# A change to a kernel

A Trainium2 kernel in raw Bass. Each change is traced through the code before it is run; then its result is given, and at the end why.

## The inputs

From the reference program:

~~~python
D_MODEL = 1024
BATCH = 1
SEQ = 2048
DEPTH = 1
DEC_BATCH = 1
DEC_SEQ = 32
PAST_LEN = 4096
CHUNK = 64
Q_BLOCK = 2 * CHUNK
HEAD_DIM = 64
D_R = D_MODEL // 2
D_F = D_MODEL - D_R
D_MIX = D_R + D_F
RWKV_HEADS = D_R // HEAD_DIM
FOX_HEADS = D_F // HEAD_DIM
DECAY_LORA = 64
A_LORA = 64
G_LORA = 128
RWKV_COLS = 3 * D_R + DECAY_LORA + A_LORA + G_LORA
FOX_COLS = 3 * D_F + FOX_HEADS + D_F
IN_COLS = RWKV_COLS + FOX_COLS
SHIFT = 2
N_EXPERTS = 32
N_GROUPS = 4
EXPERTS_PER_GROUP = N_EXPERTS // N_GROUPS
TOP_K = 2
D_EXPERT = D_MODEL // 2
MOE_BLOCK = 128
ALPHA = (2 * DEPTH) ** 0.25
BETA = (8 * DEPTH) ** -0.25
FORGET_BIAS = 3.0
LN_EPS = 1e-5
GN_EPS = 64e-5
QK_EPS = 1e-6
SCALE = HEAD_DIM ** -0.5
kernel_name = 'hybrid_rwkv7_fox_grouped_moe_stream_step'
~~~

The reference program's inputs, by name, type and shape:

~~~text
x_prompt: float32 [1, 2048, 1024]
x_sample: float32 [1, 32, 1024]
cache_fox_k: float32 [1, 1, 4096, 8, 64]
cache_fox_v: float32 [1, 1, 4096, 8, 64]
cache_fox_logf: float32 [1, 1, 4096, 8]
state_rwkv: float32 [1, 1, 8, 64, 64]
state_rwkv_shift: float32 [1, 1, 1, 1792]
w_in: float32 [1, 1024, 3848]
rwkv_mu: float32 [1, 1792]
rwkv_w0: float32 [1, 512]
rwkv_w2: float32 [1, 64, 512]
rwkv_a0: float32 [1, 512]
rwkv_a2: float32 [1, 64, 512]
rwkv_g2: float32 [1, 128, 512]
rwkv_k_k: float32 [1, 512]
rwkv_k_a: float32 [1, 512]
rwkv_r_k: float32 [1, 8, 64]
rwkv_lnx_w: float32 [1, 512]
rwkv_lnx_b: float32 [1, 512]
fox_b_f: float32 [1, 8]
fox_q_g: float32 [1, 64]
fox_k_g: float32 [1, 64]
w_out: float32 [1, 1024, 1024]
ln1_g: float32 [1, 1024]
ln1_b: float32 [1, 1024]
ln2_g: float32 [1, 1024]
ln2_b: float32 [1, 1024]
router_w: float32 [1024, 32]
router_b: float32 [32]
moe_w1: float32 [1, 32, 1024, 512]
moe_w3: float32 [1, 32, 1024, 512]
moe_w2: float32 [1, 32, 512, 1024]
~~~

## The kernel

This version passes the check below. Parts that the changes do not touch are left out, as marked.

~~~python
from contextlib import ExitStack
import concourse.bass as bass
from concourse import mybir
F32 = mybir.dt.float32
I32 = mybir.dt.int32
U32 = mybir.dt.uint32
ALU = mybir.AluOpType
ACT = mybir.ActivationFunctionType
AX_X = mybir.AxisListType.X
P = 128
D = 1024
KD = D // P
SEQ = 2048
NEW = 32
PAST = 4096
NT = SEQ // P
TILES = NT + 1
ROWS = TILES * P
HEADS = 8
DH = 64
DG = HEADS * DH
PAIRS = HEADS // 2
LORA = 64
RCOLS = 3 * DG + 2 * LORA + P
FCOLS = 3 * DG + HEADS + DG
RCH = RCOLS // P
# ... lines 27 to 32 left out
HALF_BLOCKS = (2 * TOKENS + EXPERTS * (HALF_ROWS - 1)) // HALF_ROWS
# ... lines 34 to 36 left out
GN_EPS = 64e-5
# ... lines 38 to 42 left out
class Steps:
# ... lines 44 to 46 left out
    def begin(self, eng):
        eng.nop().then_inc(self.sem, self.ahead * len(self.names))
    def done(self, name):
        assert self.names[self.at % len(self.names)] == name, (self.names[self.at % len(self.names)], name)
        self.at += 1
        return self.sem, 1
    def after(self, name, t):
        return self.sem, (t + self.ahead) * len(self.names) + self.names.index(name) + 1
def hold(eng, sem):
    eng.sem_inc(sem, 1)
def begin_stores(eng, stored, per_tile=16):
# ... lines 58 to 61 left out
        for slot in (0, 1):
            tile(2 * j + slot, slot, j)
    tile(NT, 0, NT // 2, **last)
def constants(nc, ctx):
    keep = {}
    def sb(name, shape, dt=F32):
        keep[name] = ctx.enter_context(nc.sbuf_tensor(name, shape, dt))
# ... lines 69 to 71 left out
    ident, ones, upto, before, after = (sb(n, [P, P]) for n in ("ident", "ones", "upto", "before", "after"))
    halves, causal = sb("halves", [P, P]), sb("causal", [P, P])
# ... lines 74 to 84 left out
        keep[name] = info[:, i, :]
# ... lines 86 to 101 left out
        for out, back, op, col, row, base, fill in shapes:
# ... lines 103 to 120 left out
def fox_projection(nc, io, keep):
    with ExitStack() as ctx:
# ... lines 123 to 130 left out
        xT = sb("f_xT", [P, 2, KD, P])
# ... lines 132 to 137 left out
        sq = sb("f_sq", [P, DG])
# ... lines 139 to 170 left out
        def _(sp):
            begin_stores(sp, stored, 16 * STORES)
            begin_stores(sp, turned_stored)
            def frames(t):
                if t < NT:
                    sp.dma_start(x[:, t % 2, :], io["x_prompt"][0, t * P:(t + 1) * P, :]).then_inc(x_loaded[t % 2], 16)
                else:
                    sp.wait_ge(pool_ready, 1)
                    sp.dma_start(x[0:NEW, 0, :], io["x_sample"][0]).then_inc(x_loaded[0], 16)
# ... lines 180 to 193 left out
            def stores(t):
# ... lines 195 to 205 left out
                for kind, src in (("qT", qT), ("kT", kT)):
                    sp.dma_start(io[kind][:, :, at].rearrange("a p t -> p a t"),
                                 src[:, slot, :].rearrange("p (a t) -> p a t", a=PAIRS)).then_inc(stored[slot], 16)
# ... lines 209 to 228 left out
        def _(eng):
# ... lines 230 to 234 left out
            def turn_x(u):
                eng.wait_ge(x_loaded[u % 2], 16 * (u // 2 + 1))
                for half in (0, 1):
                    eng.wait_ge(*xact.after(f"xT{half}", u - 1))
# ... lines 239 to 241 left out
                    mm.then_inc(*xpe.done(f"xT{half}"))
# ... lines 243 to 302 left out
        def _(eng):
# ... lines 304 to 306 left out
            def copy_x(u):
# ... lines 308 to 310 left out
                for half in (0, 1):
                    eng.wait_ge(*xpe.after(f"xT{half}", u))
                    eng.copy(xT[:, u % 2, half * 4:half * 4 + 4, :], X[half][:, :].rearrange("p (k t) -> p k t", k=4))\
                       .then_inc(*xact.done(f"xT{half}"))
# ... lines 315 to 318 left out
            def tile(t):
                slot = t % 2
                for n, (name, bank) in enumerate((("q", Q), ("k", K))):
                    eng.wait_ge(*pe.after(name, t))
                    eng.wait_ge(*dve.after(f"{name}1", t - 1))
                    eng.copy(qk[:, n, :], bank[:, :]).then_inc(*act.done(name))
# ... lines 325 to 333 left out
                eng.wait_ge(*dve.after("mean", t))
                eng.activation(ss[:, 1, :], ss[:, 0, :], ACT.Sqrt).then_inc(*act.done("rms"))
# ... lines 336 to 345 left out
        def _(eng):
# ... lines 347 to 353 left out
            def squares(t, n, name):
                eng.wait_ge(*act.after(name, t))
                eng.wait_ge(*(dve.after("ss0", t) if n else dve.after("ss1", t - 1)))
                eng.tensor_tensor(sq[:, :], qk[:, n, :], qk[:, n, :], ALU.mult).then_inc(*dve.done(f"sq{n}"))
                eng.wait_ge(*dve.after(f"sq{n}", t))
                eng.tensor_reduce(ss[:, 0, n * HEADS:(n + 1) * HEADS],
                                  sq[:, :].rearrange("p (h d) -> p h d", d=DH), AX_X, ALU.add).then_inc(*dve.done(f"ss{n}"))
# ... lines 361 to 367 left out
            def tile(t):
# ... lines 369 to 384 left out
                eng.tensor_scalar(ss[:, 0, :], ss[:, 0, :], 1.0 / DH, QK_EPS, ALU.mult, ALU.add)\
                   .then_inc(*dve.done("mean"))
                eng.wait_ge(*act.after("rms", t))
                eng.reciprocal(ss[:, 2, :], ss[:, 1, :]).then_inc(*dve.done("rs"))
# ... lines 389 to 414 left out
C = 64
LEVELS = 6
def rwkv(nc, io, keep):
    semaphores = []
    with ExitStack() as ctx:
# ... lines 420 to 426 left out
        w2 = sb("r_w2", [P, DG])
        g2 = sb("r_g2", [P, DG])
        mu = sb("r_mu", [P, RCH])
        par = sb("r_par", [P, 7, PAIRS])
        one_ka = sb("r_one_ka", [P, PAIRS])
        xT = sb("r_xT", [P, 2, KD, P])
        pr = sb("r_pr", [P, RCH, P + 1])
        last = sb("r_last", [P, RCH])
        xs = sb("r_xs", [P, RCH, P])
        th = sb("r_th", [LORA, P])
        sg = sb("r_sg", [P, P])
        def quad(name):
            return sb(name, [P, PAIRS, P])
        ld, a, kk, sq, nrm, kf, beta = (quad("r_" + n) for n in ("ld", "a", "kk", "sq", "nrm", "kf", "beta"))
        g, bv = sb("r_g", [P, 2, PAIRS, P]), sb("r_bv", [P, 2, PAIRS, P])
# ... lines 442 to 446 left out
        hop = sb("r_hop", [P, 2, PAIRS])
# ... lines 448 to 452 left out
        st, sbar = sb("r_st", [P, PAIRS, C]), sb("r_sbar", [P, PAIRS, C])
        y, ysq, ys = quad("r_y"), quad("r_ysq"), quad("r_ys")
# ... lines 455 to 475 left out
        pre_uses = [("l", (0,), ("act", "l")),
                    ("k", (1,), ("act", "k")), ("zw", (2,), ("act", "ld")), ("za", (3,), ("act", "a")),
# ... lines 478 to 481 left out
        for n in range(2, LEVELS + 1):
            in_hand += [(f"t{n}", (0, 1), ("act", f"t{n}")), (f"u{n}", (2, 3), ("dve", f"x{n}" if n < LEVELS else f"xT{n}"))]
        for c in (0, 1):
            in_hand += [(f"rhs{c}", (0, 1), ("dve", f"rhs{c}")), (f"y{c}", () if c else (2, 3), ("dve", "y")),
                        (f"sa{c}", (0,), ("act", f"sa{c}")), (f"st{c}", (1,), ("dve", f"st{c}")), (f"w{c}", (), None)]
        pre = Steps(sem("r_pre_pe_steps"), [u[0] for u in pre_uses])
        pe = Steps(sem("r_pe_steps"), [u[0] for u in in_hand])
        pact = Steps(sem("r_pre_act_steps"), ["l", "th", "sg", "k", "ld", "a", "nrm", "g", "r", "e1", "e2",
                                              "v", "kT", "bT", "vT", "akv"])
        act = Steps(sem("r_act_steps"), [f"t{n}" for n in range(2, LEVELS + 1)] + ["sa0", "sa1", "y"])
        pdve = Steps(sem("r_pre_dve_steps"), [
            "dl", "xl", "dk", "xk", "kkr", "sq", "scan", "mid0", "mid1", "nmax", "rn", "kk", "ka1", "ka2", "kf", "beta",
            "hop", "dr", "xr", "A", "B", "K", "R", "mab", "x1", "xT1", "mrb", "dv", "xv", "mk"])
        dve = Steps(sem("r_dve_steps"), [f"{k}{n}" for n in range(2, LEVELS + 1) for k in ("xT", "x")
                                         if not (k == "x" and n == LEVELS)]
                    + ["sb0", "rhs0", "st0", "sb1", "rhs1", "st1", "y", "fin"])
        bonus_pe, bonus_dve = Steps(sem("r_bonus_pe_steps"), ["bs"]), Steps(sem("r_bonus_dve_steps"), ["rk1", "rk2", "bv"])
        tail_pe, tail_act = Steps(sem("r_tail_pe_steps"), ["mean", "var"]), Steps(sem("r_tail_act_steps"), ["std"])
        tail = Steps(sem("r_tail_steps"), ["yc", "ysq", "var", "rstd", "y1", "y2", "y3", "y4", "out"])
# ... lines 501 to 508 left out
                found.append(engines[u[2][0]].after(u[2][1], t if before else t - 1))
            return found
        def four(ap):
            return ap.rearrange("p (a t) -> p a t", a=PAIRS)
        def pre_bank(i):
# ... lines 514 to 519 stand in the diff
            return tile.rearrange("p (b a) t -> p b (a t)", b=2)
        def by_channel(ap):
            return ap.rearrange("o (c p) -> p (o c)", p=P)
        def over(ap, n=P):
            return ap.unsqueeze(2).broadcast_to([P, ap.shape[1], n])
# ... lines 525 to 527 left out
        def _(sp):
            begin_stores(sp, out_stored)
            def turned_rows(t, slot):
                sp.dma_start(xT[:, slot, :, :].rearrange("p k t -> p (k t)"),
                             io["xT"][bass.ds(t, 1), :, :].rearrange("o p c -> p (o c)")).then_inc(x_loaded[slot], 16)
            turned_rows(0, 0)
            turned_rows(1, 1)
            with nc.allow_non_contiguous_dma(reason="vectors of parameters, channels in rows"):
                loads = [(w2[0:LORA, :], io["rwkv_w2"][0]), (w2[LORA:P, :], io["rwkv_a2"][0]),
                         (g2[:, :], io["rwkv_g2"][0]), (mu[:, :], by_channel(io["rwkv_mu"]))]
                for n, name in enumerate(("w0", "a0", "k_k", "k_a", "r_k", "lnx_w", "lnx_b")):
                    v = io["rwkv_" + name]
                    v = v.rearrange("o h d -> o (h d)") if name == "r_k" else v
                    loads.append((par[:, n, :], by_channel(v)))
                for dst, src in loads:
                    sp.dma_start(dst, src).then_inc(weights_loaded, 16)
# ... lines 544 to 550 left out
            def store(t, slot):
                sp.wait_ge(*tail.after("out", t))
# ... lines 553 to 583 left out
        def _(eng):
            pool.begin(eng)
            n = 0
            for turned in (0, 1):
                for level in range(LEVELS):
# ... lines 589 to 601 left out
                    eng.affine_select(out=cols, in_=cols, compare_op=ALU.is_ge, fill=0.0, base=low + s - 1,
                                      pattern=[[2 * s, nb], [0, s]], channel_multiplier=-1).then_inc(masks_ready, 2)
                    n += 1
            def roll(u):
                eng.wait_ge(*pdve.after("xv", u - 1))
                hold(eng, pool_held)
                if isinstance(u, int) and u == 0:
                    eng.memset(pr[:, :, 0:1], 0.0).then_inc(*pool.done("roll"))
                elif isinstance(u, int) and u == NT:
# ... lines 611 to 621 left out
            def prepare(u, slot, j):
                roll(u)
                identity(u, "X", X, f"u{LEVELS}")
                identity(u, "XT", XT, "sa1")
            def tile(t, slot, j, first=False, following=True):
                if following:
# ... lines 628 to 632 left out
        def _(eng):
            pe.begin(eng)
            pre.begin(eng)
            bonus_pe.begin(eng)
            tail_pe.begin(eng)
# ... lines 638 to 647 left out
                    eng.wait_ge(*s)
            def project_x(u, slot, turn):
                eng.wait_ge(x_loaded[slot], 16 * (turn + 1))
            def project(u, slot, name, f):
                i, k = PARTS[name]
# ... lines 653 to 661 stand in the diff
                eng.wait_ge(*pact.after("th", u))
                eng.wait_ge(*pdve.after("xl", u))
                pre_free("zw", u)
                pre_free("za", u)
                if not (isinstance(u, int) and u == 0):
                    eng.wait_ge(*bonus_dve.after("bv", u - 1))
# ... lines 668 to 683 stand in the diff
                pre_free("ss", u)
                eng.matmul(pre_bank(3), keep["halves"][:, :], sq[:, :, :].rearrange("p a t -> p (a t)"), start=True, stop=True)\
                   .then_inc(*pre.done("ss"))
            def turn(u, name, bank, src, made):
                eng.wait_ge(*made)
                pre_free(name, u)
                for p in range(PAIRS):
                    mm = eng.transpose(pre_bank(bank)[:, p * P:(p + 1) * P], src[:, p, :], ident)
# ... lines 692 to 705 left out
            def decay_with(u, s, name, src, tile):
# ... lines 707 to 709 left out
                for p in range(PAIRS):
                    for c in (0, 1):
                        for e in (0, 1):
                            h = half_of(e)
                            mm = eng.matmul(tile[half_of(c), e, p * P:(p + 1) * P].rearrange("q (b t) -> q b t", b=2),
                                            src[h, p, toks(c)], ar[h, s, p, :, toks(c)], start=True, stop=True)
# ... lines 716 to 743 left out
            def turned_products(t, n):
# ... lines 745 to 747 left out
                else:
                    eng.wait_ge(*dve.after(f"xT{n - 1}", t))
# ... lines 750 to 771 left out
            def from_state(t, s, c):
                free(f"rhs{c}", t)
                eng.wait_ge(*dve.after(f"sb{c}", t))
                hold(eng, pe_held)
                for p in range(PAIRS):
                    for e in (0, 1):
                        h = half_of(e)
                        mm = eng.matmul(CA[half_of(c), e, p * C:(p + 1) * C], ar[h, s, p, 0, toks(c)], sbar[h, p, :],
                                        start=True, stop=True)
                mm.then_inc(*pe.done(f"rhs{c}"))
                if c == 0:
                    free("y0", t)
                else:
                    eng.wait_ge(*pe.after("w0", t))
                hold(eng, pe_held)
                for first in ((0, 2), (2, 0)):
                    for i in (0, 1):
                        for e in ((0, 1) if first[0] == 0 else (1, 0)):
                            p, h = first[e] + i, half_of(e)
                            at = i * P + c * C
                            mm = eng.matmul(CB[h, p // 2, at:at + C], sbar[h, p, :], ar[h, s, p, 1, toks(c)],
                                            start=True, stop=True)
                mm.then_inc(*pe.done(f"y{c}"))
            def solved(t, c):
                free(f"sa{c}", t)
                eng.wait_ge(*dve.after(f"rhs{c}", t))
                if c == 0:
                    eng.wait_ge(*dve.after(f"xT{LEVELS}", t))
                hold(eng, pe_held)
                h = half_of(c)
                for e in (0, 1):
                    for p in range(PAIRS):
                        at = (e * PAIRS + p) * C
                        mm = eng.matmul(CA[h, 0, at:at + C], XT[h, e, p, :], rhs[h, e, p, :], start=True, stop=True)
                mm.then_inc(*pe.done(f"sa{c}"))
            def to_state(t, c):
                free(f"st{c}", t)
                eng.wait_ge(*act.after(f"sa{c}", t))
                hold(eng, pe_held)
                h = half_of(c)
                for p in range(PAIRS):
                    for e in (0, 1):
                        k = half_of(e)
                        eng.matmul(CA[k, 1, p * C:(p + 1) * C], ktok[h, p, k], vtok[h, p, k], start=True, stop=False)
                    for e in (0, 1):
                        k = half_of(e)
                        mm = eng.matmul(CA[k, 1, p * C:(p + 1) * C], btok[h, p, k], sa[h, e, p, :], start=False, stop=True)
                mm.then_inc(*pe.done(f"st{c}"))
                for p in range(PAIRS):
                    at = 4 * C + (p % 2) * P + c * C
                    for e in (0, 1):
                        k = half_of(e)
                        eng.matmul(CB[k, p // 2, at:at + C], vtok[h, p, k], mk[h, e, p, 1, :], start=True, stop=False)
                    for e in (0, 1):
# ... lines 826 to 847 stand in the diff
                    if following:
                        project(u, s, name, f)
                turned_products(t, 2)
                if isinstance(t, int) and t == NT:
# ... lines 852 to 854 left out
                if following:
                    project_x(u, s, j + slot)
                products(t, 2)
                turn(t, "vT", 0, xs[:, 8:12, :], pdve.after("xv", t))
                if not first:
                    mean(t - 1, *pdve.after("mk", t))
                keyed_values(t)
                turned_products(t, 3)
                fill("l", 0)
                fill("l", 1)
# ... lines 865 to 867 left out
                fill("k", 0)
                turned_products(t, 4)
                fill("k", 1)
                products(t, 4)
                bonus_sums(t, first)
                fill("k", 2)
                turned_products(t, 5)
                fill("k", 3)
                products(t, 5)
                if following:
                    lora(u)
                turned_products(t, 6)
                fill("r", 0)
                products(t, 6)
                fill("r", 1)
                if following:
                    lora_gate(u)
                from_state(t, slot, 0)
                fill("r", 2)
                if following:
                    head_sums(u)
# ... lines 889 to 902 stand in the diff
                if isinstance(t, int) and t >= NT - 1:
                    eng.wait_ge(*dve.after("fin", t))
                    if t == NT - 1:
                        eng.wait_ge(stream_loaded, 32)
# ... lines 907 to 909 left out
                    for p in range(PAIRS):
                        mm = eng.transpose(PA[0:DH, 0, p * P:(p + 1) * P], st[:, p, :], ident)
# ... lines 912 to 918 left out
            mean(NT, *bonus_dve.after("bv", NT))
            variance(NT)
        @block.scalar
        def _(eng):
            act.begin(eng)
            pact.begin(eng)
            tail_act.begin(eng)
            def at_least(u, n):
                return not (isinstance(u, int) and u < n)
            def project(u, name):
# ... lines 929 to 931 left out
                bank = pre_bank({"l": 0, "k": 1, "v": 0, "r": 1}[name])
                eng.copy(pr[:, i:k, 1:P + 1], bank[:, 0:(k - i) * P].rearrange("p (a t) -> p a t", t=P))\
                   .then_inc(*pact.done(name))
            def lora_inputs(u):
                eng.wait_ge(*pdve.after("xl", u))
                eng.wait_ge(*pre.after("zg", u - 1))
                eng.activation(th[:, :], xs[0:LORA, 12, :], ACT.Tanh).then_inc(*pact.done("th"))
                eng.activation(sg[:, :], xs[:, 13, :], ACT.Sigmoid).then_inc(*pact.done("sg"))
            def lora_outputs(u, s):
                for name, bank, dst, n, read in (("ld", 2, ld, 0, "scan"), ("a", 3, a, 1, "beta")):
                    eng.wait_ge(*pre.after({"ld": "zw", "a": "za"}[name], u))
                    eng.wait_ge(*pdve.after(read, u - 1))
                    for p in range(PAIRS):
                        ins = eng.activation(dst[:, p, :], four(pre_bank(bank))[:, p, :], ACT.Sigmoid, bias=par[:, n, p:p + 1])
                    ins.then_inc(*pact.done(name))
            def lora_gate(u, s):
                eng.wait_ge(*pre.after("zg", u))
                if at_least(u, 2):
                    eng.wait_ge(*tail.after("out", u - 2))
                eng.copy(g[:, s, :, :], four(pre_bank(2))).then_inc(*pact.done("g"))
            def norms(u):
                eng.wait_ge(*pre.after("ss", u))
                eng.wait_ge(*pdve.after("kk", u - 1))
                eng.activation(nrm[:, :, :], four(pre_bank(3)), ACT.Sqrt).then_inc(*pact.done("nrm"))
# ... lines 956 to 964 left out
            def tokens(u, name, bank, dst):
                eng.wait_ge(*pre.after(name, u))
                eng.wait_ge(*pe.after("w1", u - 1))
                eng.copy(dst[:, :, :], four(pre_bank(bank))).then_inc(*pact.done(name))
# ... lines 969 to 972 left out
            def prepare(u, s, j):
# ... lines 974 to 978 left out
                norms(u)
                lora_gate(u, s)
                project(u, "r")
                decays(u, s)
# ... lines 983 to 989 stand in the diff
                    ins = eng.copy(t1[:, :, :, :].rearrange("p e a t -> p e (a t)"), CA[:, :, 0:4 * C])
                else:
                    ins = eng.copy(t1[:, :, :, C // 2:C], eight(CA)[:, :, :, C // 2:C])
                ins.then_inc(*act.done(f"t{n}"))
            def solved(t, c):
                h = half_of(c)
                eng.wait_ge(*pe.after(f"sa{c}", t))
                eng.copy(sa[h, :, :, :].rearrange("p e a t -> p (e a t)"), CA[h, 0, :]).then_inc(*act.done(f"sa{c}"))
            def tile(t, slot, j, first=False, following=True):
# ... lines 999 to 1005 left out
                if following:
# ... lines 1007 to 1010 left out
                if following:
                    lora_inputs(u)
                turned_products(t, 5)
                if following:
                    project(u, "k")
                turned_products(t, 6)
                if following:
                    lora_outputs(u, s)
                    norms(u)
                solved(t, 0)
                if following:
# ... lines 1022 to 1029 stand in the diff
                if following:
                    project(u, "v")
            run(eng, prepare, tile)
            root(NT)
        @block.vector
        def _(eng):
# ... lines 1036 to 1045 left out
                eng.tensor_copy(earlier[h, 0, :], keep["before"][h, h])
                eng.tensor_copy(earlier[h, 1, :], keep["upto"][h, h])
                eng.tensor_copy(later[h, :], keep["after"][h, h])
            eng.memset(cum[:, :, 0:1], 0.0)
            eng.memset(st[:, :, :], 0.0)
            eng.wait_ge(weights_loaded, 16 * 11)
            eng.tensor_scalar(one_ka[:, :], par[:, 3, :], -1.0, 1.0, ALU.mult, ALU.add).then_inc(prepared, 2)
# ... lines 1053 to 1055 left out
            tail.begin(eng)
            bonus_dve.begin(eng)
            xr, xk, xv = xs[:, 0:4, :], xs[:, 4:8, :], xs[:, 8:12, :]
# ... lines 1059 to 1062 left out
            def put(steps, name, u, ins):
                ins.then_inc(*steps.done(name))
                eng.wait_ge(*steps.after(name, u))
# ... lines 1066 to 1068 left out
            def change(u, name, *emptied_by):
# ... lines 1070 to 1073 left out
                put(pdve, "d" + name, u, eng.tensor_tensor(xs[:, i:k, :], pr[:, i:k, 0:P], pr[:, i:k, 1:P + 1], ALU.subtract))
            def mixed(u, name):
                i, k = PARTS[name]
                for n in range(i, k):
                    ins = eng.scalar_tensor_tensor(out=xs[:, n, :], in0=xs[:, n, :], scalar=mu[:, n:n + 1],
                                                   in1=pr[:, n, 1:P + 1], op0=ALU.mult, op1=ALU.add)
                put(pdve, "x" + name, u, ins)
            def low_ranks(u):
                shift(u, "l", pre.after("za", u - 1), pact.after("sg", u - 1))
            def keys(u):
                shift(u, "k")
                put(pdve, "kkr", u, eng.tensor_tensor(kk[:, :, :], xk, over(par[:, 2, :]), ALU.mult))
                eng.wait_ge(*bonus_pe.after("bs", u - 1))
                eng.tensor_tensor(sq[:, :, :], kk[:, :, :], kk[:, :, :], ALU.mult).then_inc(*pdve.done("sq"))
            def sums(u):
                eng.wait_ge(*pact.after("ld", u))
                if isinstance(u, int) and u == NT:
                    eng.memset(ld[:, :, NEW:P], 0.0).then_inc(cleared, 1)
                    eng.wait_ge(cleared, 1)
                hold(eng, held)
                for p in range(PAIRS):
                    ins = eng.tensor_tensor_scan(out=cum[:, p, 1:P + 1], data0=keep["ones"][:, :], data1=ld[:, p, :],
                                                 initial=0.0, op0=ALU.mult, op1=ALU.add)
                put(pdve, "scan", u, ins)
                eng.wait_ge(*pact.after("e2", u - 1))
                for c in (0, 1):
                    a0 = c * C
                    eng.tensor_tensor(mid[:, c, :, :], cum[:, :, a0:a0 + C + 1], over(cum[:, :, a0 + C // 2], C + 1),
                                      ALU.subtract).then_inc(*pdve.done(f"mid{c}"))
# ... lines 1103 to 1121 left out
                put(pdve, "hop", u, eng.tensor_tensor(hop[:, s, :].unsqueeze(2), e1[:, s, 0, :, C:C + 1], e2[:, s, 1, :, 0:1], ALU.mult))
# ... lines 1123 to 1132 left out
            def bonus_keys(t):
                eng.wait_ge(*pre.after("ss", t))
                put(bonus_dve, "rk1", t, eng.tensor_tensor(sq[:, :, :], xr, kf[:, :, :], ALU.mult))
                eng.tensor_tensor(sq[:, :, :], sq[:, :, :], over(par[:, 4, :]), ALU.mult).then_inc(*bonus_dve.done("rk2"))
            def bonus(t, s):
                eng.wait_ge(*bonus_pe.after("bs", t))
                eng.tensor_tensor(bv[:, s, :, :], four(pre_bank(2)), xv, ALU.mult).then_inc(*bonus_dve.done("bv"))
# ... lines 1140 to 1167 left out
            def prepare(u, s, j):
                low_ranks(u)
                keys(u)
                sums(u)
# ... lines 1172 to 1178 left out
            def merged(t, n):
# ... lines 1180 to 1184 left out
                eng.copy_predicated(XT[:, :, :, lo:C], each(mask[:, 1, n - 1, lo:C], lo), eight(CB)[:, :, :, lo:C])\
                   .then_inc(*dve.done(f"xT{n}"))
                if n < LEVELS:
                    eng.copy_predicated(X[:, :, :, :], each(mask[:, 0, n - 1, :], 0), eight(CB, 4 * C)).then_inc(*dve.done(f"x{n}"))
            def from_state(t, s, c):
                if c == 0:
                    eng.wait_ge(*dve.after("fin", t - 1))
                    if isinstance(t, int) and t == NT:
                        eng.wait_ge(state_dve, 2)
                    factor = e2[:, s, 0, :, 0:1].broadcast_to([P, PAIRS, C])
                else:
                    factor = over(hop[:, s, :], C)
                eng.tensor_tensor(sbar[:, :, :], st[:, :, :], factor, ALU.mult).then_inc(*dve.done(f"sb{c}"))
            def right_side(t, c):
                h = half_of(c)
                eng.wait_ge(*pe.after(f"rhs{c}", t))
                eng.wait_ge(*pact.after("akv", t))
                eng.tensor_tensor(rhs[h, :, :, :].rearrange("p e a t -> p e (a t)"), CA[h, :, 0:4 * C],
                                  akv[h, :, :, :].rearrange("p e a t -> p e (a t)"), ALU.add).then_inc(*dve.done(f"rhs{c}"))
            def new_state(t, c):
                eng.wait_ge(*pe.after(f"st{c}", t))
# ... lines 1206 to 1237 stand in the diff
                    if not first:
                        rest(t - 1, s, j - 1 + slot, *names)
                merged(t, 2)
                before("yc", "ysq")
                bonus_keys(t)
                merged(t, 3)
                before("var")
                if following:
# ... lines 1246 to 1250 left out
                if following:
# ... lines 1252 to 1254 left out
                from_state(t, slot, 0)
                right_side(t, 0)
                if following:
                    sums(u)
                before("y3", "y4", "out")
# ... lines 1260 to 1277 stand in the diff
                if isinstance(t, int) and t == NT - 1:
                    eng.wait_ge(state_pe, 1)
                    eng.tensor_copy(io_st[:, :, :], PA[0:DH, 0, :].rearrange("v (h k) -> v h k", h=HEADS)).then_inc(state_dve, 1)
                    eng.wait_ge(state_pe, 2)
                    eng.tensor_copy(st[:, :, :], PA[:, 1, 0:PAIRS * DH].rearrange("p (a v) -> p a v", a=PAIRS))\
                       .then_inc(state_dve, 1)
            run(eng, prepare, tile)
            rest(NT, 0, NT // 2, "yc", "ysq", "var", "rstd", "y1", "y2", "y3", "y4", "out")
# ... lines 1286 to 1295 left out
def fox_prompt(nc, io, keep):
    with ExitStack() as ctx:
# ... lines 1298 to 1312 left out
        def pair_input(par, what, a, n):
            return inputs[par][a // LATE][:, what, a % LATE:a % LATE + n]
# ... lines 1315 to 1321 left out
        sums = sb("a_sums", [P, 2, 4])
# ... lines 1323 to 1428 left out
        def _(sp):
            def queries_and_keys(j):
                par = j % 2
# ... lines 1432 to 1466 left out
        def _(pool):
            nc.clear_and_free_semaphores(keep["spent"])
            for kind, j, *rest in steps:
                if kind != "S":
                    continue
                for t, c, m in rest[0]:
                    if c < len(chunks(t)) - 1:
                        continue
                    par, n = j % 2, mask_no[j, t]
                    pool.wait_ge((early_loaded if (t + 1) * P <= LATE else late_loaded)[par], 64 * (j // 2 + 1))
# ... lines 1477 to 1482 left out
        def _(eng):
            ident = keep["ident"][:, :]
            def scores(j, group):
                par = j % 2
                for t, c, m in group:
                    if c == 0:
                        eng.wait_ge((early_loaded if (t + 1) * P <= LATE else late_loaded)[par], 64 * (j // 2 + 1))
                    n = chunk_no[j, t, c]
                    for e in (0, 1):
# ... lines 1492 to 1494 left out
                        eng.matmul(score[n % 2][e][:, 0:m], pair_input(par, QUERY, t * P, P)[rows, :],
                                   pair_input(par, KEY, c * 512, m)[rows, :], start=True, stop=True).then_inc(scored, 1)
# ... lines 1497 to 1567 left out
        def _(eng):
            def reduce(j, group):
                par = j % 2
                for t, c, m in group:
# ... lines 1572 to 1576 left out
                    if c == 0:
                        eng.wait_ge((early_loaded if (t + 1) * P <= LATE else late_loaded)[par], 64 * (j // 2 + 1))
# ... lines 1579 to 1600 left out
            def read_oT(j, b):
# ... lines 1602 to 1609 left out
                if 2 * b >= HALF // P:
                    eng.tensor_tensor(sums[:, count % 2, :], total[:, s, 0, :], total[:, s, 1, :], ALU.add).then_inc(summed, 1)
                    eng.wait_ge(summed, j * (BANDS // 2) + b - BANDS // 2 + 1)
                    eng.reciprocal(inv[:, count % 2, :], sums[:, count % 2, :]).then_inc(inverted, 1)
                else:
                    eng.reciprocal(inv[:, count % 2, :], total[:, s, 0, :]).then_inc(inverted, 1)
# ... lines 1616 to 1636 left out
def load_rows(sp, io, keep, t, slot, x_src, rows=P):
# ... lines 1638 to 1642 left out
def fox_sample(nc, io, keep):
# ... lines 1644 to 1650 left out
    with ExitStack() as ctx:
# ... lines 1652 to 1674 left out
        pT, on = kT[:, 0, 0:3, :], kT[:, 1, 0, 0:P].rearrange("p (g d) -> p g d", g=2)
# ... lines 1676 to 1875 left out
        def _(eng):
# ... lines 1877 to 1922 left out
            eng.reciprocal(inv[:, :], all_total[:, :]).then_inc(totals_added, 1)
# ... lines 1924 to 1932 left out
def normalise(eng, dve, held, act_after, z, stats, mv, std, t):
# ... lines 1934 to 1942 left out
    eng.reciprocal(mv[:, 3:4], std).then_inc(*dve.done("rstd"))
# ... lines 1944 to 1965 left out
    eng.indirect_dma_start(out=keep["e_x"][:, s, :], out_offset=None, in_=io["h"][:, :],
                           in_offset=bass.IndirectOffsetOnAxis(ap=index, axis=0),
                           bounds_check=ROWS - 1, oob_is_err=False).then_inc(keep["e_x_loaded"][s], 16)
def mix(nc, io, keep):
    with ExitStack() as ctx:
# ... lines 1971 to 1974 left out
        FT = ctx.enter_context(nc.psum_tensor("m_FT", [P, 512], F32))
        M = [[ctx.enter_context(nc.psum_tensor(f"m_M{s}{b}", [P, 512], F32)) for b in range(2)] for s in range(2)]
        HT = [ctx.enter_context(nc.psum_tensor(f"m_HT{b}", [P, 512], F32)) for b in range(2)]
# ... lines 1978 to 1985 left out
        stats, mv, std = sb("m_stats", [P, 2, 6]), sb("m_mv", [P, 4]), sb("m_std", [P, 1])
# ... lines 1987 to 2000 left out
        COUNTS = [(SC, 2 * EXPERTS, 8 * EXPERTS)] * 3 + [(M[1][0], 0, 8 * EXPERTS), (M[1][1], 0, 8 * EXPERTS)]
# ... lines 2002 to 2010 left out
        cmp, be, fresh = sb("d_cmp", [P, 2, EXPERTS]), sb("d_be", [P, 2]), sb("d_fresh", [P, 1])
# ... lines 2012 to 2015 left out
        sums = sb("d_sums", [P, HALF_BLOCKS])
        info_row, frames, frames_back = FT, HT[0], HT[1]
# ... lines 2018 to 2033 left out
        sact = Steps(sem("m_std_act_steps"), ["std"])
# ... lines 2035 to 2098 left out
        def _(eng):
# ... lines 2100 to 2142 left out
            def ranks(n):
                lo, hi = ROUTED[n]
                bank, at_before, at_total = COUNTS[n]
# ... lines 2146 to 2190 left out
        def _(eng):
# ... lines 2192 to 2198 left out
            def deviation(t):
                eng.wait_ge(*dve.after("eps", t))
                eng.activation(std[:, :], mv[:, 2:3], ACT.Sqrt).then_inc(*sact.done("std"))
# ... lines 2202 to 2225 left out
        def _(eng):
# ... lines 2227 to 2264 left out
            def choose(n):
                lo, hi = ROUTED[n]
                g, m = slice(lo, hi), hi - lo
                def over(ap, rest):
                    return ap.unsqueeze(2).broadcast_to([P, m, rest])
# ... lines 2270 to 2308 left out
            def bases(n):
                lo, hi = ROUTED[n]
                bank, at_before, at_total = COUNTS[n]
# ... lines 2312 to 2314 left out
                for t in range(lo, hi):
                    eng.wait_ge(based, t + 1)
                    total = bank[:, at_total + (t - lo) * EXPERTS:at_total + (t - lo + 1) * EXPERTS]
                    following = base[:, t + 1, :] if t < NT else keep["counts"][:, :]
                    eng.tensor_tensor(following, base[:, t, :], total, ALU.add).then_inc(based, 1)
                if n < LAST:
                    earlier(n)
            def earlier(n):
                lo, hi = ROUTED[n]
                bank, at_before, at_total = COUNTS[n]
# ... lines 2325 to 2400 left out
            eng.tensor_copy(sums[:, :], frames[:, 0:HALF_BLOCKS]).then_inc(sums_copied, 1)
# ... lines 2402 to 2410 left out
def experts(nc, io, keep):
    with ExitStack() as ctx:
# ... lines 2413 to 2416 left out
        KE = DE // P
# ... lines 2418 to 2422 left out
        w2 = sb("e_w2", [P, 3, KE, D])
# ... lines 2424 to 2428 left out
        xT = sb("e_xT", [P, 2, KD, P])
# ... lines 2430 to 2500 left out
        def _(eng):
# ... lines 2502 to 2505 left out
            def turn_x(b, s, j):
                eng.wait_ge(x_loaded[s], 16 * (j + 1))
                for half in (0, 1):
# ... lines 2509 to 2511 left out
                    mm.then_inc(*xpe.done(f"xT{half}"))
# ... lines 2513 to 2563 left out
        def _(eng):
# ... lines 2565 to 2568 left out
            def copy_x(b, s):
                eng.wait_ge(*xpe.after("xT0", b))
                eng.wait_ge(*pe.after("h3", b - 2))
                eng.copy(xT[:, s, 0:4, :], XT[0][:, :].rearrange("p (k t) -> p k t", k=4)).then_inc(*xact.done("xT0"))
# ... lines 2573 to 2588 left out
            eng.copy(xT[:, 0, 0:4, :], XT[0][:, :].rearrange("p (k t) -> p k t", k=4)).then_inc(*xact.done("xT0"))
# ... lines 2590 to 2593 left out
        def _(eng):
# ... lines 2595 to 2621 left out
            eng.tensor_copy(xT[:, 0, 4:8, :], XT[1][:, :].rearrange("p (k t) -> p k t", k=4)).then_inc(*xdve.done("xT1"))
            over_blocks_ahead(eng, body, lambda b, s, j: (turned(b), rest(b, s, j)))
def combine(nc, io, keep):
    with ExitStack() as ctx:
# ... lines 2626 to 2629 left out
        SLOTS = 4
# ... lines 2631 to 2637 left out
        stats, mv, std = sb("z_stats", [P, SLOTS, 2, 6]), sb("z_mv", [P, SLOTS, 5]), sb("z_std", [P, SLOTS])
# ... lines 2639 to 2646 left out
        act = Steps(sem("z_act_steps"), ["std", "norm"])
        dve = Steps(sem("z_dve_steps"), ["stats", "mv", "eps", "rstd", "shift"])
        done = Steps(sem("z_done_steps"), ["gain", "out"])
# ... lines 2650 to 2718 left out
        def _(eng):
# ... lines 2720 to 2737 left out
            for t in range(TILES):
# ... lines 2739 to 2742 left out
                eng.activation(std[:, s:s + 1], mv[:, s, 2:3], ACT.Sqrt).then_inc(*act.done("std"))
                norm(t)
        @block.vector
        def _(eng):
# ... lines 2747 to 2750 left out
            def put(steps, name, t, ins):
                ins.then_inc(*steps.done(name))
                eng.wait_ge(*steps.after(name, t))
# ... lines 2754 to 2758 left out
            for t in range(TILES):
# ... lines 2760 to 2768 left out
                eng.wait_ge(*act.after("std", t))
# ... lines 2770 to 2773 left out
def build(nc, io):
    with ExitStack() as ctx:
        keep = constants(nc, ctx)
        io["xT"] = nc.dram_tensor("scratch_xT", (TILES, P, D), F32, kind="Internal").ap()
# ... lines 2778 to 2841 left out
~~~

## The check

Each version is built for the chip and then run in the instruction-level simulator with its race detector on. The run must end, and the outputs must be finite and agree with the reference within bounds. A version can fail by a data race, a semaphore race, a deadlock, NaN or inf, wrong values, a read of memory that it has not written, or a refusal by the build. The simulator fills memory that was never written with NaN and refuses most reads of bytes that still belong to an earlier tile.

## Change 1, to the kernel above

~~~diff
--- before.py
+++ after.py
@@ -514,6 +514,8 @@
             return (PA, PB)[i // 2][:, i % 2, :]
         def eight(tile, at=0):
             return tile[:, :, at:at + 4 * C].rearrange("p e (a t) -> p e a t", a=PAIRS)
+        def frames(u):
+            return NEW if isinstance(u, int) and u == NT else P
         def half_of(e):
             return slice(e * DH, (e + 1) * DH)
         def by_banks(tile):
@@ -653,9 +655,10 @@
                 bank = {"l": 0, "k": 1, "v": 0, "r": 1}[name]
                 if f == 0:
                     pre_free(name, u)
+                n = frames(u)
                 for d in range(KD):
-                    mm = eng.matmul(pre_bank(bank)[:, f * P:(f + 1) * P], w[:, d, (i + f) * P:(i + f + 1) * P],
-                                    xT[:, slot, d, :], start=(d == 0), stop=(d == KD - 1))
+                    mm = eng.matmul(pre_bank(bank)[:, f * P:f * P + n], w[:, d, (i + f) * P:(i + f + 1) * P],
+                                    xT[:, slot, d, 0:n], start=(d == 0), stop=(d == KD - 1))
                 if f == k - i - 1:
                     mm.then_inc(*pre.done(name))
             def lora(u):
@@ -668,16 +671,18 @@
                 if not (isinstance(u, int) and u < 2):
                     eng.wait_ge(*tail.after("var", u - 2))
                 zw, za = four(pre_bank(2)), four(pre_bank(3))
+                n = frames(u)
                 for p in range(PAIRS):
-                    mw = eng.matmul(zw[:, p, :], w2[0:LORA, p * P:(p + 1) * P], th[:, :], start=True, stop=True)
-                    ma = eng.matmul(za[:, p, :], w2[LORA:P, p * P:(p + 1) * P], xs[LORA:P, 12, :], start=True, stop=True)
+                    mw = eng.matmul(zw[:, p, 0:n], w2[0:LORA, p * P:(p + 1) * P], th[:, 0:n], start=True, stop=True)
+                    ma = eng.matmul(za[:, p, 0:n], w2[LORA:P, p * P:(p + 1) * P], xs[LORA:P, 12, 0:n], start=True, stop=True)
                 mw.then_inc(*pre.done("zw"))
                 ma.then_inc(*pre.done("za"))
             def lora_gate(u):
                 eng.wait_ge(*pact.after("sg", u))
                 pre_free("zg", u)
+                n = frames(u)
                 for p in range(PAIRS):
-                    mm = eng.matmul(four(pre_bank(2))[:, p, :], g2[:, p * P:(p + 1) * P], sg[:, :], start=True, stop=True)
+                    mm = eng.matmul(four(pre_bank(2))[:, p, 0:n], g2[:, p * P:(p + 1) * P], sg[:, 0:n], start=True, stop=True)
                 mm.then_inc(*pre.done("zg"))
             def head_sums(u):
                 eng.wait_ge(*pdve.after("sq", u))
@@ -826,22 +831,22 @@
                         k = half_of(e)
                         mm = eng.matmul(CB[k, p // 2, at:at + C], sa[h, e, p, :], mrb[h, e, p, :], start=False, stop=True)
                 mm.then_inc(*pe.done(f"w{c}"))
-            def into_sums(bank, src):
-                return eng.matmul(pre_bank(bank), keep["halves"][:, :], src[:, :, :].rearrange("p a t -> p (a t)"),
-                                  start=True, stop=True)
+            def into_sums(bank, src, n):
+                return eng.matmul(pre_bank(bank)[:, 0:PAIRS * n].rearrange("p (a t) -> p a t", a=PAIRS), keep["halves"][:, :],
+                                  src[:, :, 0:n], start=True, stop=True)
             def mean(t, *emptied_by):
                 eng.wait_ge(*emptied_by)
                 eng.wait_ge(*dve.after("y", t))
-                into_sums(2, y).then_inc(*tail_pe.done("mean"))
+                into_sums(2, y, frames(t)).then_inc(*tail_pe.done("mean"))
             def variance(t):
                 eng.wait_ge(*tail.after("ysq", t))
-                into_sums(3, ysq).then_inc(*tail_pe.done("var"))
+                into_sums(3, ysq, frames(t)).then_inc(*tail_pe.done("var"))
             def bonus_sums(t, first):
                 eng.wait_ge(*pdve.after("mk", t))
                 if not first:
                     eng.wait_ge(*tail.after("yc", t - 1))
                 eng.wait_ge(*bonus_dve.after("rk2", t))
-                into_sums(2, sq).then_inc(*bonus_pe.done("bs"))
+                into_sums(2, sq, P).then_inc(*bonus_pe.done("bs"))
             def tile(t, slot, j, first=False, following=True):
                 u, s = t + 1, 1 - slot
                 def fill(name, f):
@@ -889,14 +894,14 @@
                 solved(t, 0)
                 fill("r", 3)
                 to_state(t, 0)
-                fill("v", 0)
-                from_state(t, slot, 1)
-                fill("v", 1)
-                solved(t, 1)
-                fill("v", 2)
-                to_state(t, 1)
-                fill("v", 3)
                 if following:
+                    fill("v", 0)
+                    from_state(t, slot, 1)
+                    fill("v", 1)
+                    solved(t, 1)
+                    fill("v", 2)
+                    to_state(t, 1)
+                    fill("v", 3)
                     decays(u, s)
                 state_steps(t)
             def state_steps(t):
@@ -983,7 +988,8 @@
                 project(u, "v")
             def root(t):
                 eng.wait_ge(*tail.after("var", t))
-                eng.activation(ysq[:, :, :], ys[:, :, :], ACT.Sqrt).then_inc(*tail_act.done("std"))
+                n = frames(t)
+                eng.activation(ysq[:, :, 0:n], ys[:, :, 0:n], ACT.Sqrt).then_inc(*tail_act.done("std"))
             def turned_products(t, n):
                 eng.wait_ge(*pe.after(f"t{n}", t))
                 if n < LEVELS:
@@ -1022,8 +1028,12 @@
                     lora_gate(u, s)
                     project(u, "r")
                     decays(u, s)
-                solved(t, 1)
-                eng.wait_ge(*pe.after("w1", t))
+                if following:
+                    solved(t, 1)
+                    eng.wait_ge(*pe.after("w1", t))
+                else:
+                    eng.wait_ge(*pe.after("w0", t))
+                    eng.nop().then_inc(*act.done("sa1"))
                 if not first:
                     eng.wait_ge(*tail.after("y1", t - 1))
                 eng.copy(by_banks(y[:, :, :]), CB[:, :, 4 * C:8 * C]).then_inc(*act.done("y"))
@@ -1206,32 +1216,35 @@
                 put(dve, f"st{c}", t, eng.tensor_tensor(st[:, :, :], CA[:, 1, 0:4 * C].rearrange("p (a t) -> p a t", a=PAIRS),
                                                         sbar[:, :, :], ALU.add))
             def rest(t, s, j, *names):
+                n = frames(t)
+                def sums(bank):
+                    return pre_bank(bank)[:, 0:PAIRS * n].rearrange("p (a t) -> p a t", a=PAIRS)
                 for name in names:
                     if name == "yc":
                         eng.wait_ge(*tail_pe.after("mean", t))
-                        put(tail, name, t, eng.scalar_tensor_tensor(out=y[:, :, :], in0=four(pre_bank(2)), scalar=-1.0 / DH,
-                                                                    in1=y[:, :, :], op0=ALU.mult, op1=ALU.add))
+                        put(tail, name, t, eng.scalar_tensor_tensor(out=y[:, :, 0:n], in0=sums(2), scalar=-1.0 / DH,
+                                                                    in1=y[:, :, 0:n], op0=ALU.mult, op1=ALU.add))
                     elif name == "ysq":
-                        eng.tensor_tensor(ysq[:, :, :], y[:, :, :], y[:, :, :], ALU.mult).then_inc(*tail.done(name))
+                        eng.tensor_tensor(ysq[:, :, 0:n], y[:, :, 0:n], y[:, :, 0:n], ALU.mult).then_inc(*tail.done(name))
                     elif name == "var":
                         eng.wait_ge(*tail_pe.after("var", t))
-                        eng.tensor_scalar(ys[:, :, :], four(pre_bank(3)), 1.0 / DH, GN_EPS, ALU.mult, ALU.add)\
+                        eng.tensor_scalar(ys[:, :, 0:n], sums(3), 1.0 / DH, GN_EPS, ALU.mult, ALU.add)\
                            .then_inc(*tail.done(name))
                     elif name == "rstd":
                         eng.wait_ge(*tail_act.after("std", t))
-                        put(tail, name, t, eng.reciprocal(ys[:, :, :], ysq[:, :, :]))
+                        put(tail, name, t, eng.reciprocal(ys[:, :, 0:n], ysq[:, :, 0:n]))
                     elif name == "y1":
-                        put(tail, name, t, eng.tensor_tensor(ys[:, :, :], ys[:, :, :], y[:, :, :], ALU.mult))
+                        put(tail, name, t, eng.tensor_tensor(ys[:, :, 0:n], ys[:, :, 0:n], y[:, :, 0:n], ALU.mult))
                     elif name == "y2":
-                        put(tail, name, t, eng.tensor_tensor(ys[:, :, :], ys[:, :, :], over(par[:, 5, :]), ALU.mult))
+                        put(tail, name, t, eng.tensor_tensor(ys[:, :, 0:n], ys[:, :, 0:n], over(par[:, 5, :], n), ALU.mult))
                     elif name == "y3":
-                        put(tail, name, t, eng.tensor_tensor(ys[:, :, :], ys[:, :, :], over(par[:, 6, :]), ALU.add))
+                        put(tail, name, t, eng.tensor_tensor(ys[:, :, 0:n], ys[:, :, 0:n], over(par[:, 6, :], n), ALU.add))
                     elif name == "y4":
-                        put(tail, name, t, eng.tensor_tensor(ys[:, :, :], ys[:, :, :], bv[:, s, :, :], ALU.add))
+                        put(tail, name, t, eng.tensor_tensor(ys[:, :, 0:n], ys[:, :, 0:n], bv[:, s, :, 0:n], ALU.add))
                     else:
                         eng.wait_ge(*pact.after("g", t))
                         eng.wait_ge(out_stored[s], 16 * (j + 1))
-                        eng.tensor_tensor(out[:, s, :, :], ys[:, :, :], g[:, s, :, :], ALU.mult).then_inc(*tail.done(name))
+                        eng.tensor_tensor(out[:, s, :, 0:n], ys[:, :, 0:n], g[:, s, :, 0:n], ALU.mult).then_inc(*tail.done(name))
             def tile(t, slot, j, first=False, following=True):
                 u, s = t + 1, 1 - slot
                 def before(*names):
@@ -1260,18 +1273,21 @@
                 if following:
                     inverse_norms(u)
                 new_state(t, 0)
-                from_state(t, slot, 1)
-                right_side(t, 1)
                 if following:
+                    from_state(t, slot, 1)
+                    right_side(t, 1)
                     normed_keys(u)
                     scaled_keys(u, s)
                     shift(u, "r")
                     decayed(u, s)
                     received(u, s)
-                new_state(t, 1)
                 if following:
+                    new_state(t, 1)
                     masked(u, t)
                 else:
+                    put(dve, "sb1", t, eng.tensor_tensor(st[:, :, :], st[:, :, :], over(hop[:, slot, :], C), ALU.mult))
+                    eng.nop().then_inc(*dve.done("rhs1"))
+                    eng.nop().then_inc(*dve.done("st1"))
                     sum_of_y(t)
                 put(dve, "fin", t, eng.tensor_tensor(st[:, :, :], st[:, :, :], e1[:, slot, 1, :, C:C + 1].broadcast_to([P, PAIRS, C]),
                                                      ALU.mult))
~~~

### Trace

1. The hunks in order:
   - `frames(u)` is new and gives 32 for the integer `NT`, else 128.
   - PE `project`, `lora` and `lora_gate` write and stream only `n` columns per 128-column slot of pre banks 0 to 3.
   - `into_sums` takes `n` and writes a compact `4*n` columns of bank 2 or 3. `bonus_sums` keeps `P`.
   - PE `tile` moves `from_state(…,1)`, `solved(t,1)`, `to_state(t,1)` and the `v` fills under `following`.
   - ACT `root` narrows `ysq` and `ys`.
   - ACT `tile`, when nothing follows, waits for `w0` and issues a nop for `sa1`.
   - DVE `rest` narrows `y`, `ysq`, `ys`, `bv`, `g` and `out`.
   - DVE `tile`, when nothing follows, replaces chunk 1 by `st *= hop` and two nops for `rhs1` and `st1`.

2. When does `following` turn false? The driver ends with `tile(NT, 0, NT // 2, **last)`. The keyword arguments of that call are left out too, but `u = t + 1` would be tile 17, which has no input, and `mean(NT, …)` follows the run. So the false case is t = 16, slot 0, j = 8. At t = 15 chunk 1 still runs. For loop variables and for t = 0, `frames` returns 128, so those slices equal the old ones.

3. PE step counts at t = 16. `pe` ends at `w0` of that tile; `rhs1`, `y1`, `sa1`, `st1` and `w1` never arrive. Who waits for them? DVE `right_side(t,1)` and `new_state(t,1)` are now guarded. ACT `solved(t,1)` and the `w1` wait are guarded. ACT `tokens` waits for `w1` of `u - 1`, at most tile 15. The Pool `identity(u, "XT", XT, "sa1")` belongs to preparing u, at most 16, and also looks one tile back. The body of `sum_of_y` is left out. In the printed lines its natural source is ACT's `y`, already ordered after `w0`. No printed wait needs the missing five.

4. PE order after the skip. `to_state(16,0)` waits for `act.after("sa0", 16)`, which ACT gives from `solved(t,0)` before the changed branch. `state_steps(16)` waits for `dve.after("fin", 16)`, so DVE must complete all its steps without chunk 1 on PE. DVE needs `st0` from PE, given before `w0`. No cycle appears.

5. ACT nop. `Steps.done` asserts the name order `sa0, sa1, y`; the nop supplies `sa1`. A nop is a sequencer instruction and may fire before earlier engine work completes (the Trainium skill, PSUM page). Could it overtake `sa0`? ACT first waits `pe.after("w0", t)`. PE reaches `w0` only after its wait on `sa0`. So `sa0` has incremented before the nop, and the later `y` copy adds its own count on completion. No wait is met by the wrong increment.

6. DVE nops. The names run `st0, sb1, rhs1, st1, y, fin`. `new_state(t,0)` uses `put`, which waits for `st0`. The new `put(dve, "sb1", …)` waits for the multiply itself. Only then do the two nops fire, in sequencer order. `sum_of_y` comes next, so the assertion order holds. Nobody at t = 16 uses `rhs1` or `st1` as evidence of data. The in-place `st` multiply has the same shape and same base for input and output, and finishes before `fin` reads `st`.

7. State arithmetic. The old chunk 1 made `sbar = st * over(hop)` and `st = CA + sbar`. If the padding keys contribute zero, CA is zero and `st * hop` is the same value. `hop[:, slot, :]` for slot 0 was made while preparing u = 16 with `s = 0`. `ld[:, :, NEW:P]` is still set to zero before the scan, so `hop` and `e1` carry no decay of the padding.

8. Do padding columns now bring unwritten data? ACT `project` still copies `bank[:, 0:(k - i) * P]`, all 128 columns per slot, while PE wrote 32. Bank 0 was fully written by the earlier `v` and `vT`; bank 1 by `k` and `r`; banks 2 and 3 by `zw`, `za` and the sums at full width. So columns 32 to 127 hold finite values of earlier uses. These writes are ordered through the same PE queue, whose matmuls complete in program order. Neither NaN nor a race comes from them.

9. Do the stale columns reach the state? They give nonzero k, a and v for tokens 32 to 127 where x was zero. Chunk 0 includes tokens 32 to 63, and `to_state` contracts `ktok[h, p, k]` over all 64. Before the change, token 32 was nonzero too: `mixed` forms `mu * (pr[31] - pr[32]) + pr[32]`, with `pr[31]` the last real token. Without a clear of its key and beta, that token would have added to the final state while `ld` there is zero. The passing kernel therefore needs a treatment of padding beyond zero x. It stands in left-out lines near `scaled_keys`, `decayed` or the token copies. Whether it covers `NEW:P` or only one column cannot be read; the printed `ld` clear covers `NEW:P`. This stays the main open point.

10. Do stale columns reach the real outputs? Masks keep only earlier tokens for `before` and `upto`, so tokens 0 to 31 take nothing from 32 and later. The solve is triangular. `cum` is a forward scan, and its midpoint at offset 32 is the sum through token 31. `sq` sums stay nonnegative, so `Sqrt` is fed legally. No printed path poisons columns 0 to 31.

11. ACT's `y` copy at t = 16 reads all of `CB[:, :, 4 * C:8 * C]`. The chunk 1 columns hold results of earlier products, written and finite. Waiting for `w0` orders all PE writes to CB in this tile, since `w1` and `y1` no longer exist. No collision remains there.

12. Compact sums. For NT, `into_sums` writes bank columns 0 to 127 as (a, 32), with halves against `src[:, :, 0:n]`. `rest` reads `[:, 0:PAIRS * n]` rearranged the same way. Real tile 15 uses n = 128 on both sides, even when finished during tile 16, since `t - 1` is the integer 15. The output stays within one bank, float32, start and stop in one matmul. `bonus` reads `four(pre_bank(2))` at full width, which `bonus_sums` with `P` fills.

13. Tail shapes: `over(par[:, 5, :], n)` gives [128, 4, n], matching `ys`. The local `sums` in `rest` hides the outer function only inside `rest`, which does not call it. `root` and `rstd` agree on 0:n. `out[:, 0, :, 32:128]` keeps tile 14's finite values; a full-width store would place them in padding rows only.

14. Accumulation in `project`: each f runs its eight matmuls without interruption, `start` at d = 0, over the same 32 columns. `zw` and `za` alternate in different banks, each start and stop at once. Operand rows 64 to 127 for `w2` and `xs` are unchanged.

15. Weighing: the riskiest access is the full-width ACT copy of banks that PE filled only to column 32. Earlier full-width writes close the uninitialised read. Wrong values in the sample state would follow only if the unseen padding treatment were narrower than `NEW:P`; the next risk is an unseen wait in `sum_of_y`. The printed code points to a version that passes.

Verdict before the run: it passes the check (chance of passing: 77 in 100).

### Result

The version passed the check. It also gave the right result on a Trainium2 chip.

## Why change 1 passed

A near version failed with a semaphore race:

~~~text
SemaphoreRace: PE (I-14244) waits for semaphore $154 r_act_steps >= 142, which can be met by Activation (I-15469) (incremented it to 142) and also by Activation (I-15470) (incremented it to 143): on hardware the wait may pass after either.
~~~

From that version to this one:

~~~diff
--- before.py
+++ after.py
@@ -1033,6 +1033,6 @@
                     eng.wait_ge(*pe.after("w1", t))
                 else:
+                    eng.wait_ge(*pe.after("w0", t))
                     eng.nop().then_inc(*act.done("sa1"))
-                    eng.wait_ge(*pe.after("w0", t))
                 if not first:
                     eng.wait_ge(*tail.after("y1", t - 1))
~~~

The fragile place is the substitute `eng.nop().then_inc(*act.done("sa1"))` when nothing follows. `act` has eight names, and the message's numbers fit one start-up round: at tile 16, 17 * 8 = 136, so `sa0` is 142 and `sa1` is 143. PE's `to_state(16, 0)` waits for `act.after("sa0", t)`, the 142 in the message. Activation I-15469 is likely the `solved(t, 0)` copy and I-15470 the nop.

In the near version the nop stood before the wait for `w0`. The Trainium skill's PSUM page says a nop's increment can fire while earlier engine work is still in flight. The nop could then raise 141 to 142 and release PE before `sa` was written.

Here `eng.wait_ge(*pe.after("w0", t))` stands first. PE issues the matmul that signals `w0` only after its own wait for `sa0`, so 142 can come only from the copy, and the nop only makes 143. The rule comes from the message and that page, the protection from the code.

DVE's two nops are likewise behind `put(dve, "sb1", …)`, which waits for the multiply's own completion.

The trace in hindsight. The forecast was right. Step 5 decided it: it asked whether the nop could overtake `sa0` and closed that with the `w0` wait and PE's earlier wait on `sa0`. The near version's message shows that the race arises when the nop comes before that wait. Recounted: five PE steps are missing, `rhs1`, `y1`, `sa1`, `st1` and `w1`. Step 15 named the full-width ACT copy as riskiest and left the nop order out of its ranking, though step 5 had settled it. Step 9 rested on left-out padding lines and step 3 on the unseen `sum_of_y`. The pass settles that values stay within bounds and no race arises there, without showing which hidden line does it.

To carry over. Where skipped work is replaced by a nop that keeps a step semaphore's count, check that a wait or an explicit drain before the nop already implies completion of the previous engine instruction counted on that semaphore. Without either, the nop can meet a wait meant for that instruction.
